# A change to a kernel

A Trainium2 kernel in raw Bass. Each change is traced through the code before it is run; then its result is given, and at the end why.

## The inputs

From the reference program:

~~~python
D_MODEL = 1024
BATCH = 1
SEQ = 1024
DEPTH = 2
GRID_W = 64
CTX_LEN = 256
N_MIXERS = 4
N_A = (DEPTH + 3) // N_MIXERS
N_B = (DEPTH + 2) // N_MIXERS
N_C = (DEPTH + 1) // N_MIXERS
N_D = DEPTH // N_MIXERS
EPS = 1e-6
ROPE_THETA = 10000.0
Q_BLOCK = 128
D_RNN = 1280
RG_BLOCKS = 8
RG_BW = D_RNN // RG_BLOCKS
RG_CONV = 4
RG_CONV_LEFT = 2
RG_C = 8.0
NA_HEADS = 16
NA_DH = D_MODEL // NA_HEADS
NA_KR = 8
NA_KC = 16
GQA_HEADS = 16
GQA_KV = 4
GQA_GROUP = GQA_HEADS // GQA_KV
GQA_DH = D_MODEL // GQA_HEADS
DIFF_HEADS = 8
DIFF_DH = D_MODEL // (2 * DIFF_HEADS)
D_FF = 2816
FFN_CONV = 3
kernel_name = 'hybrid_interleaved_diffusion_trunk'
_drawn_inputs = setup_inputs
def setup_inputs(seed: int = 0) -> dict:
    key = jax.random.key(seed)
    ks = iter(jax.random.split(key, 40))
    f32 = jnp.float32
    D = D_MODEL
    def nrm(shape, scale):
        return jax.random.normal(next(ks), shape, f32) * scale
    def gain(shape):
        return 1.0 + nrm(shape, 0.05)
    u = jax.random.uniform(next(ks), (N_A, 2, D_RNN), f32, 0.9, 0.999)
    return {
        'x': nrm((BATCH, SEQ, D), 1.0),
        'c': nrm((BATCH, D), 1.0),
        'ctx': nrm((BATCH, CTX_LEN, D), 1.0),
        'c_ctx': nrm((D,), 1.0),
        'mod_w': nrm((DEPTH, D, 6 * D), 0.5 * D ** -0.5),
        'mod_b': nrm((DEPTH, 6 * D), 0.02),
        'norm1_g': gain((DEPTH, D)),
        'norm2_g': gain((DEPTH, D)),
        'rg_w_in': nrm((N_A, D, 2 * D_RNN), D ** -0.5),
        'rg_conv_w': nrm((N_A, RG_CONV, D_RNN), RG_CONV ** -0.5),
        'rg_conv_b': nrm((N_A, D_RNN), 0.02),
        'rg_wa': nrm((N_A, 2, RG_BLOCKS, RG_BW, RG_BW), RG_BW ** -0.5),
        'rg_ba': nrm((N_A, 2, D_RNN), 0.02),
        'rg_wx': nrm((N_A, 2, RG_BLOCKS, RG_BW, RG_BW), RG_BW ** -0.5),
        'rg_bx': nrm((N_A, 2, D_RNN), 0.02),
        'rg_lam': jnp.log(u) - jnp.log1p(-u),
        'rg_w_out': nrm((N_A, D_RNN, D), D_RNN ** -0.5),
        'na_w_in': nrm((N_B, D, 3 * D), D ** -0.5),
        'na_rpb': nrm((N_B, NA_HEADS, 2 * NA_KR - 1, 2 * NA_KC - 1), 0.1),
        'na_w_out': nrm((N_B, D, D), D ** -0.5),
        'gqa_w_in': nrm((N_C, D, (GQA_HEADS + 2 * GQA_KV) * GQA_DH), D ** -0.5),
        'gqa_q_norm': gain((N_C, GQA_DH)),
        'gqa_k_norm': gain((N_C, GQA_DH)),
        'gqa_w_out': nrm((N_C, GQA_HEADS * GQA_DH, D), (GQA_HEADS * GQA_DH) ** -0.5),
        'diff_w_in': nrm((N_D, D, 3 * D), D ** -0.5),
        'diff_lq1': nrm((N_D, DIFF_DH), 0.1),
        'diff_lk1': nrm((N_D, DIFF_DH), 0.1),
        'diff_lq2': nrm((N_D, DIFF_DH), 0.1),
        'diff_lk2': nrm((N_D, DIFF_DH), 0.1),
        'diff_subln_g': gain((N_D, 2 * DIFF_DH)),
        'diff_w_out': nrm((N_D, D, D), D ** -0.5),
        'ffn_w_up': nrm((DEPTH, D, 2 * D_FF), D ** -0.5),
        'ffn_conv_w': nrm((DEPTH, FFN_CONV, 2 * D_FF), FFN_CONV ** -0.5),
        'ffn_conv_b': nrm((DEPTH, 2 * D_FF), 0.02),
        'ffn_w_down': nrm((DEPTH, D_FF, D), D_FF ** -0.5),
        'final_g': gain((D,)),
    }
def setup_inputs(seed=0):
    import zlib
    import numpy as np
    out = dict(_drawn_inputs(seed))
    spreads = {}
    factors = {'norm2_g': 2.751,
     'rg_conv_b': 2.989,
     'rg_ba': 31.759,
     'rg_bx': 8.0,
     'na_rpb': 41.196,
     'ffn_conv_b': 7.325}
    for name, (base, spread) in spreads.items():
        noise = np.random.default_rng([zlib.crc32(name.encode()), seed]).standard_normal(out[name].shape)
        drawn = base * np.exp(spread * noise) if base else spread * noise
        out[name] = jnp.asarray(drawn.astype(out[name].dtype))
    for name, factor in factors.items():
        out[name] = (out[name] * factor).astype(out[name].dtype)
    return out
~~~

## The kernel

This version passes the check below. Parts that the changes do not touch are left out, as marked.

~~~python
from contextlib import ExitStack
import concourse.bass as bass
from concourse import mybir
F32 = mybir.dt.float32
F32R = mybir.dt.float32r
ALU = mybir.AluOpType
ACT = mybir.ActivationFunctionType
AX_X = mybir.AxisListType.X
ds = bass.ds
P = 128
D = 1024
SEQ = 1024
# ... lines 13 to 18 left out
HALF = KR // 2
# ... lines 20 to 529 left out
        nc.vector.tensor_tensor(m.diag_p[:, 0:n // P, :], m.ident[:, :].unsqueeze(1).to_broadcast([P, n // P, P]),
                                root.unsqueeze(2).to_broadcast([P, n // P, P]), ALU.mult).then_inc(self.diagonal, 1)
    def spread(self, pe, c):
        nc, m = self.nc, self.m
        n = self.pieces[c][1]
        pe.wait_ge(self.diagonal, c + 1)
        b = self.BANKS[c] * BANK
        nc.tensor.matmul(m.ps[:, b:b + n], m.ones[:, :], m.diag_p[:, 0:n // P, :], start=True, stop=True).then_inc(self.spread_done, 1)
    def rstd(self, c):
        b = self.BANKS[c] * BANK
        return self.m.ps[:, b:b + self.pieces[c][1]]
    def place(self, q):
        c, k = divmod(q, KD)
        at, n = self.pieces[c]
        return c, k, at, n, 0 if at < SEQ else 1
    def z_high(self, act, q):
        m = self.m
        c, k, at, n, s = self.place(q)
        act.wait_ge(self.scaled, q + 1)
        self.nc.scalar.activation(m.zH[:, k, at:at + n], self.ztmp[:, q % 2, 0:n], ACT.Identity,
                                  bias=m.mod[:, self.l, s, self.shift + k:self.shift + k + 1]).then_inc(self.high, 1)
    def z(self, dve, q):
        nc, m = self.nc, self.m
        if q < self.n * KD:
            c, k, at, n, s = self.place(q)
            dve.wait_ge(self.spread_done, c + 1)
            if q >= 2:
                dve.wait_ge(self.low, q - 1)
            nc.vector.scalar_tensor_tensor(out=self.ztmp[:, q % 2, 0:n], in0=m.res[:, k, at:at + n], scalar=m.gain[:, self.l, self.which, s, k:k + 1],
                                           in1=self.rstd(c), op0=ALU.mult, op1=ALU.mult).then_inc(self.scaled, 1)
        if q > 0:
            c, k, at, n, s = self.place(q - 1)
            dve.wait_ge(self.high, q)
            nc.vector.scalar_tensor_tensor(out=m.zL[:, k, at:at + n], in0=self.ztmp[:, (q - 1) % 2, 0:n],
                                           scalar=m.mod[:, self.l, s, self.shift + k:self.shift + k + 1],
                                           in1=m.zH[:, k, at:at + n].bitcast(F32), op0=ALU.add, op1=ALU.subtract).then_inc(self.low, 1)
    def wait_z(self, pe, c, k):
        pe.wait_ge(self.low, c * KD + k + 1)
def piece_steps(nc, m, bank, c, at, n, k, wH, wL):
    for i, (w, z) in enumerate(((wH, m.zH), (wH, m.zL), (wL, m.zH))):
        last = nc.tensor.matmul(m.ps[:, (bank + c) * BANK:(bank + c) * BANK + n], w[:, k * P:(k + 1) * P], z[:, k, at:at + n],
                                start=(k == 0 and i == 0), stop=(k == KD - 1 and i == 2))
    return last
def product(nc, ps, slot, ntok, wH, wL, rH, rL, K, wait_input=None):
    last = None
    for k in range(K):
        if wait_input is not None:
            wait_input(k)
        for i, (w, r) in enumerate(((wH, rH), (wH, rL), (wL, rH))):
            for c, n in chunks(ntok):
                last = nc.tensor.matmul(ps[:, slot * SLOT + c:slot * SLOT + c + n], w(k), r(k)[:, c:c + n],
                                        start=(k == 0 and i == 0), stop=(k == K - 1 and i == 2))
    return last
def taps(nc, dve, order, dst, src, ws, ntok):
    for shift, w in ws:
        for a, b in segs(ntok):
            lo, hi = max(a, a - shift), min(b, b - shift)
            order(nc.vector.scalar_tensor_tensor(out=dst[:, lo:hi], in0=src[:, lo + shift:hi + shift], scalar=w, in1=dst[:, lo:hi],
                                                 op0=ALU.mult, op1=ALU.add))
def rglru(nc, m, nxt):
    t, sem, ps = m.t, m.sem, m.ps
    raw_in = [sem(f"rg_raw_in{i}") for i in range(3)]
    z_mid_act, z_mid_dve, z_high, z_low, spilled = [sem("rg_" + n) for n in ("z_mid_act", "z_mid_dve", "z_high", "z_low", "spilled")]
    PIECES = chunks(TOK)
    NQ = len(PIECES) * KD
    MADE = 2
    w_high, w_ready = sem("rg_w_high"), sem("rg_w_ready")
    unit_done, psum_free = sem("rg_unit_done"), [sem("rg_psum_free0"), sem("rg_psum_free1")]
    x_mid, taps_order, x_conv, x_high, x_ready, stack_in = [sem("rg_" + n) for n in ("x_mid", "taps_order", "x_conv", "x_high", "x_ready", "stack_in")]
    tanh_done, rest_done, whole_x, gated = [sem("rg_" + n) for n in ("tanh_done", "rest_done", "whole_x", "gated")]
    a_ready, t2_ready, root_ready = [sem("rg_" + n) for n in ("a_ready", "t2_ready", "root_ready")]
    dir_order, scans, summed, g_ready, y_ready, y_out = [sem("rg_" + n) for n in ("dir_order", "scans", "summed", "g_ready", "y_ready", "y_out")]
    mod_in, mod_used, mod_row, mod_T, mod_copied = [sem("rg_" + n) for n in ("mod_in", "mod_used", "mod_row", "mod_T", "mod_copied")]
    z_used, bias_made = sem("rg_z_used"), sem("rg_bias_made")
    y_product, y_high, last_y = [sem("rg_" + n) for n in ("y_product", "y_high", "last_y")]
    part = Bag()
    KINDS = ("r0", "i0", "r1", "i1")
    GATES = ("i0", "i1", "r0", "r1")
    NB = HALF - 1
    REM = HALF - 1
# ... lines 610 to 620 stand in the diff
            else:
                units += [("g", 1, b), ("g", 1, REM)]
    U = {unit: n for n, unit in enumerate(units)}
    blocks = []
    for kind, h, j in units:
        if kind in "xg":
            blocks.append((kind, h, j))
        elif kind == GATES[0]:
            blocks += [("main", h, j), ("stack", h, j)]
    B = {block: n for n, block in enumerate(blocks)}
    BLOCK_DMAS = [{"main": 4, "stack": 12}.get(kind, 1 if j < REM else NB) for kind, h, j in blocks]
    LAST_USE = [U[("o", h, j)] if kind in ("main", "stack") else U[(kind, h, j)] for kind, h, j in blocks]
    X_ORDER = [(h, j) for kind, h, j in units if kind == "x"]
    G_ORDER = [(h, j) for kind, h, j in units if kind == "g"]
    MOD_UNITS = [("x", 0, REM), ("x", 0, 0), ("x", 0, 1), ("g", 0, 0), ("x", 0, 2), ("g", 0, 1), ("x", 0, 3), ("g", 0, 2),
                 ("g", 0, 3), ("x", 1, 0), ("g", 0, REM), ("x", 1, 1), ("g", 1, 0), ("x", 1, 2), ("g", 1, 1), ("x", 1, 3)]
    assert len(MOD_UNITS) == 2 * KD
    def raw_count(n):
        return 16 * sum(BLOCK_DMAS[q] for q in range(n % 3, n + 1, 3) if q >= MADE)
    def chain_at(h, b, d):
        return 2 * (HALF * h + b) + d
    def tile(h, j):
        return HALF * h + j
    def xn(h, j):
        return X_ORDER.index((h, j))
    def gn(h, j):
        return G_ORDER.index((h, j))
    def src_of(unit):
        s = U[unit] % 2 * SLOT
        return ps[:, s:s + TOK]
    def xbuf(j):
        return m.xr[:, :] if j == REM else m.x[:, :]
    def xhigh(j):
        return m.xrH[:, :] if j == REM else m.xH[:, :]
    def xlow(j):
        return m.xrL[:, :] if j == REM else m.xL[:, :]
    def gate_tile(b, kind):
        i = KINDS.index(kind)
        return m.RT[i][:, :] if b == REM else m.T[:, i, :]
    def decay(b):
        return m.A2[:, :] if b == REM else m.A[:, :]
    def decay_of(h, b, d):
        return m.A3[:, :] if (h, b, d) == (1, REM, 1) else decay(b)
    def sum_of(b):
        return m.RT[1][:, :] if b == REM else m.A[:, :]
    def gate_out(h, b):
        return m.GG2[:, :] if (h, b) == (1, REM) else m.GG[:, :]
    def sync(sp):
        for n, (kind, h, j) in enumerate(blocks):
            s = n % 3
            if n < MADE:
                continue
            if n == MADE + 2:
                for k in range(KD):
                    sp.dma_start(m.xT[k], m.res[:, k, :]).then_inc(spilled, 16)
            if n >= 3 + MADE:
                sp.wait_ge(w_ready, n - 2 - MADE)
            if kind in "xg":
                load_rows(sp, m, w_in, m.wraw[:, s, :], kind, h, j, raw_in[s])
            else:
                wide = m.wraw[:, s, 0:4 * P].rearrange("p (d g c) -> p g d c", d=2, g=2)
                narrow = m.wraw[:, s, 4 * P:4 * RG_BW].rearrange("p (d g c) -> p g d c", d=2, g=2)
                rows = [(slice(0, P), slice(0, P))] if kind == "main" else [(slice(RB * i, RB * i + RB), slice(P, RG_BW)) for i in range(3)]
                for g, name in enumerate("ri"):
                    w = gate_w[name][:, NB * h + j].rearrange("d r c -> r d c")
                    for to, of in rows:
                        sp.dma_start(wide[to, g], w[of, :, 0:P]).then_inc(raw_in[s], 16)
                        sp.dma_start(narrow[to, g], w[of, :, P:RG_BW]).then_inc(raw_in[s], 16)
    def gpsimd(gp):
        def modulation(q):
            if q >= 2 * KD:
                return
            if q > 0:
                gp.wait_ge(mod_used, q)
            gp.dma_start(m.modw[:, :], mod_w[q % KD * P:(q % KD + 1) * P, MODG + q // KD * MODG:MODG + (q // KD + 1) * MODG]).then_inc(mod_in, 16)
        def stack(h, b):
            gp.wait_ge(x_ready, xn(h, REM) + 1)
            if b > 0:
                gp.wait_ge(unit_done, U[("o", h, b - 1)] + 1)
            elif h > 0:
                gp.wait_ge(scans, 2 * HALF * h)
            for i, part in enumerate((m.xrH, m.xrL, m.xrH)):
                gp.dma_start(m.xS[RB * i:RB * i + RB, :], part[RB * b:RB * b + RB, :]).then_inc(stack_in, 16)
        def whole(h, b):
            gp.wait_ge(x_ready, xn(h, b) + 1)
            if b == REM:
                gp.wait_ge(unit_done, U[("o", h, NB - 1)] + 1)
            elif tile(h, b) > 0:
                gp.wait_ge(y_ready, tile(h, b))
            nc.gpsimd.tensor_tensor(decay(b), xhigh(b).bitcast(F32), xlow(b).bitcast(F32), ALU.add).then_inc(whole_x, 1)
        def store(h, b):
            n = tile(h, b)
            gp.wait_ge(y_ready, n + 1)
            gp.dma_start(m.yT[n], m.GG[:, :]).then_inc(y_out, 16)
        def bias_rows(n):
            for q in range(8 * n, 8 * n + 8):
                gp.dma_start(m.biasT[:, q:q + 1, :, :].rearrange("h a r c -> h (a r) c"), m.rpbT[:, :, GW - 1 - q:2 * GW - 1 - q]).then_inc(bias_made, 16)
        modulation(0)
# ... lines 719 to 721 left out
        for h in range(2):
            for b in range(NB):
                whole(h, b)
                if b + 1 < NB:
# ... lines 726 to 729 left out
                bias_rows(NB * h + b)
                if (h, b) != (1, NB - 1):
# ... lines 732 to 741 left out
    def tensor(pe):
# ... lines 743 to 763 left out
        for u, unit in enumerate(units):
# ... lines 765 to 771 left out
            if kind in "xg":
                n = B[unit]
                pe.wait_ge(w_ready, n + 1 - MADE)
                wH, wL = m.wH[:, n % 3, :], m.wL[:, n % 3, :]
                if u + 1 == len(units):
# ... lines 777 to 780 left out
            else:
                n = B[("main", h, j)]
                if kind == GATES[0]:
                    pe.wait_ge(w_ready, n + 2 - MADE)
                    pe.wait_ge(x_ready, xn(h, j) + 1)
                    pe.wait_ge(stack_in, 48 * (NB * h + j + 1))
# ... lines 787 to 794 left out
            if unit in MOD_UNITS:
                q = MOD_UNITS.index(unit)
# ... lines 797 to 843 left out
    def scalar(act):
        def split(n):
            if n >= len(blocks):
                return
            act.wait_ge(raw_in[n % 3], raw_count(n))
            if n >= 3:
                act.wait_ge(unit_done, LAST_USE[n - 3] + 1)
            kind = blocks[n][0]
            if kind in "xg":
                nc.scalar.activation(m.wH[:, n % 3, :], m.wraw[:, n % 3, :], ACT.Copy).then_inc(w_high, 1)
            else:
                rows = P if kind == "main" else 3 * RB
                nc.scalar.activation(m.wH[0:rows, n % 3, 0:4 * RG_BW], m.wraw[0:rows, n % 3, 0:4 * RG_BW], ACT.Copy).then_inc(w_high, 1)
        def conv(h, j):
# ... lines 858 to 860 left out
            elif tile(h, j) > 0 and j < REM:
                prior = (h, j - 1) if j > 0 else (h - 1, NB - 1)
# ... lines 863 to 867 left out
            split(B[("x", h, j)] + 3)
        def high(h, j):
            act.wait_ge(x_conv, xn(h, j) + 1)
            nc.scalar.activation(xhigh(j), xbuf(j), ACT.Copy).then_inc(x_high, 1)
        def gelu(h, j):
            act.wait_ge(unit_done, U[("g", h, j)] + 1)
            if (h, j) == (1, REM):
                act.wait_ge(whole_x, tile(1, NB - 1) + 1)
            else:
                act.wait_ge(y_out, 16 * tile(h, j))
            nc.scalar.activation(gate_out(h, j), src_of(("g", h, j)), ACT.Gelu_apprx_tanh).then_inc(g_ready, 1)
            act.wait_ge(g_ready, gn(h, j) + 1)
            act.nop().then_inc(psum_free[U[("g", h, j)] % 2], 1)
            split(B[("g", h, j)] + 3)
        def gates(h, b):
            prior = (h, b - 1) if b > 0 else (h - 1, NB - 1)
            for n, kind in enumerate(GATES):
                i = KINDS.index(kind)
                act.wait_ge(unit_done, U[(kind, h, b)] + 1)
                if kind == "i1" and tile(h, b) > 0:
                    act.wait_ge(scans, chain_at(*prior, 1) + 1)
                if kind == "r0" and tile(h, b) > 0:
                    act.wait_ge(summed, tile(*prior) + 1)
                nc.scalar.activation(m.T[:, i, :], src_of((kind, h, b)), ACT.Tanh, scale=0.5,
                                     bias=lrucol(m, 4 if kind[0] == "i" else 3, KR * int(kind[1]) + tile(h, b))).then_inc(tanh_done, 1)
                act.wait_ge(tanh_done, 4 * (NB * h + b) + n + 1)
                act.nop().then_inc(psum_free[U[(kind, h, b)] % 2], 1)
        def rest(h, b):
            act.wait_ge(unit_done, U[("o", h, b)] + 1)
            if b == 0 and h > 0:
                act.wait_ge(y_ready, HALF * h)
            split(B[("main", h, b)] + 3)
            src = src_of(("o", h, b))
            rows = slice(RB * b, RB * b + RB)
            for i, kind in enumerate(KINDS):
                nc.scalar.activation(m.RT[i][rows, :], src[RB * i:RB * i + RB, :], ACT.Tanh, scale=0.5,
                                     bias=lrucol(m, 4 if kind[0] == "i" else 3, KR * int(kind[1]) + tile(h, REM))[rows, :]).then_inc(rest_done, 1)
            act.wait_ge(rest_done, 4 * (NB * h + b) + 4)
            act.nop().then_inc(psum_free[U[("o", h, b)] % 2], 1)
            split(B[("stack", h, b)] + 3)
        def exponents(h, b, d):
            decays(h, b, d)
            squares(h, b, d)
        def decays(h, b, d):
            n = chain_at(h, b, d)
            i = KR * d + tile(h, b)
            tr, a = gate_tile(b, KINDS[2 * d]), decay_of(h, b, d)
            if b == REM:
                act.wait_ge(rest_done, 4 * NB * (h + 1))
            if (h, b, d) == (1, REM, 1):
                act.wait_ge(whole_x, tile(1, NB - 1) + 1)
            else:
                act.wait_ge(gated, 2 * tile(h, b) + 2)
                if d == 1:
                    act.wait_ge(scans, n)
            nc.scalar.activation(a, tr, ACT.Exp, scale=lrucol(m, 2, i), bias=lrucol(m, 2, i)).then_inc(a_ready, 1)
        def squares(h, b, d):
            n = chain_at(h, b, d)
            i = KR * d + tile(h, b)
            tr = gate_tile(b, KINDS[2 * d])
            act.wait_ge(a_ready, n + 1)
            nc.scalar.activation(tr, tr, ACT.Tanh, scale=lrucol(m, 0, i), bias=lrucol(m, 0, i)).then_inc(t2_ready, 1)
        def root(h, b, d):
            n = chain_at(h, b, d)
            tr = gate_tile(b, KINDS[2 * d])
            act.wait_ge(t2_ready, n + 1)
            nc.scalar.activation(tr, tr, ACT.Sqrt).then_inc(root_ready, 1)
        def last_high(j):
            act.wait_ge(y_product, 1 if j < REM else 2)
            act.wait_ge(scans, chain_at(1, NB - 1, 1) + 1 if j < REM else chain_at(1, REM, 0) + 1)
            nc.scalar.activation(m.yH8[:, :] if j < REM else m.yH9[:, :], gate_out(1, j), ACT.Copy).then_inc(y_high, 1)
        z_mid(act, 1)
        for q in range(0, READY, 2):
            z_high_part(act, q)
            if q + 3 < READY:
                z_mid(act, q + 3)
            z_high_part(act, q + 1)
            if q == NQ // 2:
                split(MADE)
        for q in range(READY, NQ):
            z_high_part(act, q)
        act.wait_ge(spilled, 16 * KD)
        conv(0, REM)
# ... lines 951 to 956 stand in the diff
                exponents(h, b, 0)
                root(h, b, 0)
                rest(h, b)
                if (h, b) == (1, NB - 1):
                    nxt.w_high(act, 1)
                    nxt.w_high(act, 0)
                else:
                    exponents(h, b, 1)
                if b + 1 < NB:
# ... lines 966 to 972 stand in the diff
                    root(0, b, 1)
                    root(0, REM, 0)
                    high(1, REM)
                    gelu(0, b)
                    exponents(0, REM, 1)
                    root(0, REM, 1)
                    conv(1, 0)
                    high(1, 0)
                    gelu(0, REM)
                else:
                    decays(1, b, 1)
                    decays(1, REM, 0)
                    decays(1, REM, 1)
                    squares(1, b, 1)
                    squares(1, REM, 0)
                    squares(1, REM, 1)
                    nxt.high(act, 0)
                    nxt.high(act, 1)
                    gelu(1, b)
                    nxt.high(act, 2)
                    gelu(1, REM)
                    nxt.w_high(act, 2)
                    root(1, b, 1)
                    root(1, REM, 0)
                    root(1, REM, 1)
                    for k in range(3, KD):
                        nxt.high(act, k)
                    last_high(b)
                    last_high(REM)
    def vector(dve):
        to = Order(dve, taps_order)
        do = Order(dve, dir_order)
        def split(n):
            if n >= len(blocks):
                return
            s = n % 3
            dve.wait_ge(w_high, n + 1 - MADE)
            kind = blocks[n][0]
            if kind in "xg":
                nc.vector.tensor_tensor(m.wL[:, s, :], m.wraw[:, s, :], m.wH[:, s, :].bitcast(F32), ALU.subtract).then_inc(w_ready, 1)
            elif kind == "main":
                nc.vector.tensor_tensor(m.wL[:, s, 0:4 * RG_BW], m.wraw[:, s, 0:4 * RG_BW], m.wH[:, s, 0:4 * RG_BW].bitcast(F32), ALU.subtract).then_inc(w_ready, 1)
            else:
                part = slice(2 * RB, 3 * RB)
                nc.vector.tensor_tensor(m.wH[part, s, 0:4 * RG_BW], m.wraw[part, s, 0:4 * RG_BW], m.wH[part, s, 0:4 * RG_BW].bitcast(F32),
                                        ALU.subtract).then_inc(w_ready, 1)
        def conv(h, j):
            u = U[("x", h, j)]
            i = tile(h, j)
            dve.wait_ge(x_mid, xn(h, j) + 1)
            taps(nc, dve, to, xbuf(j), src_of(("x", h, j)), [(-2, vcol(m, "rg_conv_w", i)), (-1, vcol(m, "rg_conv_w", KR + i)),
                                                             (1, vcol(m, "rg_conv_w", 3 * KR + i))], TOK)
            dve.nop().then_inc(psum_free[u % 2], 1)
            dve.nop().then_inc(x_conv, 1)
            split(B[("x", h, j)] + 3)
        def low(h, j):
            dve.wait_ge(x_high, xn(h, j) + 1)
            nc.vector.tensor_tensor(xlow(j), xbuf(j), xhigh(j).bitcast(F32), ALU.subtract).then_inc(x_ready, 1)
        def gate_x(h, b, d):
            ti = gate_tile(b, KINDS[2 * d + 1])
            if b == REM:
                dve.wait_ge(rest_done, 4 * NB * (h + 1))
            else:
                dve.wait_ge(tanh_done, 4 * (NB * h + b) + d + 1)
            dve.wait_ge(whole_x, tile(h, b) + 1)
            nc.vector.scalar_tensor_tensor(out=ti, in0=ti, scalar=1.0, in1=decay(b), op0=ALU.add, op1=ALU.mult).then_inc(gated, 1)
        def prepare(h, b, d):
            tr = gate_tile(b, KINDS[2 * d])
            dve.wait_ge(root_ready, chain_at(h, b, d) + 1)
            do(nc.vector.scalar_tensor_tensor(out=tr, in0=decay_of(h, b, d), scalar=1.0, in1=tr, op0=ALU.add, op1=ALU.mult))
        def scan(h, b, d):
            tr, ti, a = gate_tile(b, KINDS[2 * d]), gate_tile(b, KINDS[2 * d + 1]), decay_of(h, b, d)
            dve.wait_ge(gated, 2 * tile(h, b) + d + 1)
            do(nc.vector.tensor_tensor(ti, ti, tr, ALU.mult))
            if d == 0:
                do(nc.vector.tensor_tensor_scan(out=tr[:, SEQ:TOK], data0=a[:, SEQ:TOK], data1=ti[:, SEQ:TOK],
                                                initial=0.0, op0=ALU.mult, op1=ALU.add))
                nc.vector.tensor_tensor_scan(out=tr[:, 0:SEQ], data0=a[:, 0:SEQ], data1=ti[:, 0:SEQ],
                                             initial=tr[:, TOK - 1:TOK], op0=ALU.mult, op1=ALU.add).then_inc(scans, 1)
            else:
                nc.vector.tensor_tensor_scan(out=tr[:, ::-1], data0=a[:, ::-1], data1=ti[:, ::-1],
                                             initial=0.0, op0=ALU.mult, op1=ALU.add).then_inc(scans, 1)
        def total(h, b):
            dve.wait_ge(scans, chain_at(h, b, 1) + 1)
            nc.vector.tensor_tensor(sum_of(b), gate_tile(b, "r0"), gate_tile(b, "r1"), ALU.add).then_inc(summed, 1)
        def output(h, b):
            dve.wait_ge(summed, tile(h, b) + 1)
# ... lines 1060 to 1066 stand in the diff
                                    (m.yH8 if j < REM else m.yH9)[:, :].bitcast(F32), ALU.subtract).then_inc(last_y, 1)
        def mod_columns(g):
            dve.wait_ge(mod_T, g + 1)
            for s in range(2):
                mod_add(nc, m, 0, s, 2 * KD * g + 2 * KD).then_inc(mod_copied, 1)
        def mod_sum(g):
            dve.wait_ge(mod_used, KD * (g + 1))
            nc.vector.tensor_copy(m.modrow[:, :], ps[:, MACC:MACC + BANK]).then_inc(mod_row, 1)
        z_mid_by_dve(dve, 0)
        z_mid_by_dve(dve, 2)
        for q in range(0, READY, 2):
            z_low_part(dve, q)
            if q + 4 < READY:
                z_mid_by_dve(dve, q + 4)
            z_low_part(dve, q + 1)
            if q == NQ // 2:
                split(MADE)
        z_mid_by_dve(dve, READY)
        for q in range(READY, NQ):
            if q + 1 < NQ:
                z_mid_by_dve(dve, q + 1)
            z_low_part(dve, q)
        conv(0, REM)
# ... lines 1090 to 1095 stand in the diff
                gate_x(h, b, 1)
                prepare(h, b, 0)
                scan(h, b, 0)
                split(B[("main", h, b)] + 3)
                split(B[("stack", h, b)] + 3)
                if (h, b) == (1, NB - 1):
                    gate_x(1, REM, 0)
                    gate_x(1, REM, 1)
                if b + 1 < NB:
                    conv(h, b + 1)
                    prepare(h, b, 1)
                    low(h, b + 1)
                    scan(h, b, 1)
                    total(h, b)
                    output(h, b)
                elif h == 0:
                    mod_sum(0)
                    gate_x(0, REM, 0)
                    gate_x(0, REM, 1)
                    conv(1, REM)
                    prepare(0, b, 1)
                    scan(0, b, 1)
                    total(0, b)
                    prepare(0, REM, 0)
                    scan(0, REM, 0)
                    low(1, REM)
                    output(0, b)
                    mod_columns(0)
                    prepare(0, REM, 1)
                    scan(0, REM, 1)
                    total(0, REM)
                    conv(1, 0)
                    low(1, 0)
                    output(0, REM)
                else:
                    nxt.w_low(dve, 1)
                    nxt.w_low(dve, 0)
                    mod_sum(1)
                    nxt.low(dve, 0)
                    nxt.low(dve, 1)
                    nxt.low(dve, 2)
                    mod_columns(1)
                    nxt.w_low(dve, 2)
                    prepare(1, b, 1)
                    scan(1, b, 1)
                    total(1, b)
                    nxt.low(dve, 3)
                    prepare(1, REM, 0)
                    scan(1, REM, 0)
                    nxt.low(dve, 4)
                    output(1, b)
                    nxt.low(dve, 5)
                    prepare(1, REM, 1)
                    scan(1, REM, 1)
                    nxt.low(dve, 6)
                    last_low(b)
                    nxt.low(dve, 7)
                    total(1, REM)
                    output(1, REM)
                    last_low(REM)
        dve.wait_ge(mod_copied, 4)
        for s in range(2):
            nc.vector.scalar_tensor_tensor(out=m.gain[:, 0, 1, s, :], in0=m.mod[:, 0, s, 4 * KD:5 * KD], scalar=1.0,
                                           in1=vcol(m, "norm2_g", 0, KD), op0=ALU.add, op1=ALU.mult).then_inc(mod_copied, 1)
            nc.vector.tensor_scalar(m.gate[:, s, :], m.mod[:, 0, s, 2 * KD:3 * KD], 0.5, None, ALU.mult).then_inc(mod_copied, 1)
        dve.wait_ge(mod_copied, 8)
    part.z_used, part.psum_free, part.unit_done, part.y_out, part.w_ready = z_used, psum_free, unit_done, y_out, w_ready
    part.mod_used, part.mod_copied = mod_used, mod_copied
    part.blocks, part.free_counts, part.whole_x, part.last_y = len(blocks) - MADE, (len(units) + 1) // 2, whole_x, last_y
    part.last_units = U[("o", 1, NB - 1)], U[("g", 1, NB - 1)], U[("g", 1, REM)]
    part.bias_made = bias_made
    part.sync, part.gpsimd, part.tensor, part.scalar, part.vector = sync, gpsimd, tensor, scalar, vector
    return part
def lrucol(m, row, i):
    return m.lru[:, row, i:i + 1]
def rg_out(nc, m, norm, nxt):
    sem, ps = m.sem, m.ps
    K = KR
    w = m.t["rg_w_out"][0]
    y_in = [sem(f"p0_y_in{k}") for k in range(KD)]
# ... lines 1176 to 1243 left out
    def w_high_of(act, mt):
# ... lines 1245 to 1248 left out
        elif mt == 1:
            act.wait_ge(rg.unit_done, rg.last_units[0] + 1)
            act.wait_ge(rg.whole_x, KR)
        elif mt == 2:
# ... lines 1253 to 1557 left out
def ffn(nc, m, l, ntok, norm, tail, nxt):
# ... lines 1559 to 1601 left out
        before = 2 if s == 0 else 1
# ... lines 1603 to 1759 left out
    def scalar(act):
        def split(first, i, u0, k, n=1):
            for k in range(k, k + n):
                s = slot(first, k)
                act.wait_ge(raw_in[s], raw_count(first, i, k))
                if first and k < 3:
                    act.wait_ge(part.prev.piece_done, norm.n)
                else:
                    act.wait_ge(unit_done, u0 + (k - 2 if first else [1, 9, 9, 10, 11, 12][k - 3]))
                nc.scalar.activation(m.wH[:, place(s), :], m.wraw[:, place(s), :], ACT.Copy).then_inc(w_high, 1)
        def rest_of_norm():
            q = 6 if norm.n == 3 else 3
            norm.z_high(act, q)
            split(True, 0, 0, 1)
            norm.root(act, norm.n - 1)
            for q in range(q + 1, norm.n * KD):
                norm.z_high(act, q)
                if q == 11:
                    split(True, 0, 0, 2)
# ... lines 1779 to 1820 left out
        def after(first, i, u0, k):
            if i == NG - 1 and k >= 8:
                return
            split(first, i, u0, k)
# ... lines 1825 to 1857 left out
    def vector(dve):
        def split(first, i, b0, k, n=1):
            for k in range(k, k + n):
                s = slot(first, k)
                dve.wait_ge(w_high, b0 + k + 1)
                nc.vector.tensor_tensor(m.wL[:, place(s), :], m.wraw[:, place(s), :], m.wH[:, place(s), :].bitcast(F32), ALU.subtract).then_inc(w_ready, 1)
        def after(first, i, b0, k):
            if i == NG - 1 and k >= 8:
                return
            split(first, i, b0, k)
        def rest_of_norm():
            q = 6 if norm.n == 3 else 4
            norm.z(dve, q)
            split(True, 0, 0, 1)
# ... lines 1872 to 1876 left out
            for q in range(q, norm.n * KD + 1):
                norm.z(dve, q)
                if q == 12:
                    split(True, 0, 0, 2)
# ... lines 1881 to 2029 left out
def attention(nc, m, norm):
# ... lines 2031 to 2143 left out
    def tensor(pe):
# ... lines 2145 to 2154 left out
        def scores(i, r):
# ... lines 2156 to 2159 left out
            elif g >= 1:
# ... lines 2161 to 2260 left out
    def split(act, n):
        b = n % 3
        act.wait_ge(raw_in[n % 2], 16 * (n // 2 + 1))
        if n == 0:
            act.wait_ge(part.prev.unit_done, LAST_UNIT)
        elif n < 3:
            act.wait_ge(part.prev.item_done, 3 * KD)
        else:
            act.wait_ge(qkv_done, n - 2)
        nc.scalar.activation(m.wH[:, place(b), :], m.wraw[:, place(n % 2), :], ACT.Copy).then_inc(w_high, 1)
    def early_scalar(act):
        split(act, 0)
    def scalar(act):
# ... lines 2274 to 2292 left out
        split(act, 1)
# ... lines 2294 to 2296 left out
        for q in range(7, norm.n * KD):
            norm.z_high(act, q)
            if q == 12:
                split(act, 2)
        act.wait_ge(spilled, 16 * (KD - HELD))
        for i in range(NP):
# ... lines 2303 to 2317 left out
            for r in range(NR):
# ... lines 2319 to 2325 left out
                if r in SPLIT_AT and i + 1 < NP:
                    split(act, 3 * i + 3 + SPLIT_AT.index(r))
# ... lines 2328 to 2479 left out
~~~

## The check

Each version is built for the chip and then run in the instruction-level simulator with its race detector on. The run must end, and the outputs must be finite and agree with the reference within bounds. A version can fail by a data race, a semaphore race, a deadlock, NaN or inf, wrong values, a read of memory that it has not written, or a refusal by the build. The simulator fills memory that was never written with NaN and refuses most reads of bytes that still belong to an earlier tile.

## Change 1, to the kernel above

~~~diff
--- before.py
+++ after.py
@@ -610,11 +610,13 @@
     w_in = t["rg_w_in"][0].rearrange("(k p) n -> p k n", p=P)
     mod_w = t["mod_w"][0]
     gate_w = {"r": t["rg_wa"][0], "i": t["rg_wx"][0]}
-    units = [("x", 0, REM), ("x", 0, 0)]
+    units = [("x", 0, REM), ("x", 0, 0), ("g", 0, 0)]
     for h in range(2):
         for b in range(NB):
             units += [(kind, h, b) for kind in GATES] + [("o", h, b)]
-            if b + 1 < NB:
+            if (h, b) == (0, 0):
+                units += [("x", 0, 1)]
+            elif b + 1 < NB:
                 units += [("x", h, b + 1), ("g", h, b)]
             elif h == 0:
                 units += [("x", 1, REM), ("g", 0, b), ("x", 1, 0), ("g", 0, REM)]
@@ -951,6 +953,7 @@
         high(0, REM)
         conv(0, 0)
         high(0, 0)
+        gelu(0, 0)
         for h in range(2):
             for b in range(NB):
                 gates(h, b)
@@ -966,7 +969,8 @@
                     conv(h, b + 1)
                     root(h, b, 1)
                     high(h, b + 1)
-                    gelu(h, b)
+                    if (h, b) != (0, 0):
+                        gelu(h, b)
                 elif h == 0:
                     conv(1, REM)
                     exponents(0, REM, 0)
@@ -1060,7 +1064,8 @@
             dve.wait_ge(g_ready, gn(h, b) + 1)
             y = gate_out(h, b)
             nc.vector.tensor_tensor(y, sum_of(b), y, ALU.mult).then_inc(y_product if (h, b) in ((1, NB - 1), (1, REM)) else y_ready, 1)
-            split(B[("g", h, b)] + 3)
+            if (h, b) != (0, 0):
+                split(B[("g", h, b)] + 3)
         def last_low(j):
             dve.wait_ge(y_high, 1 if j < REM else 2)
             nc.vector.tensor_tensor(m.yL8[:, :] if j < REM else m.yL9[:, :], gate_out(1, j),
@@ -1090,6 +1095,7 @@
         low(0, REM)
         conv(0, 0)
         low(0, 0)
+        split(B[("g", 0, 0)] + 3)
         for h in range(2):
             for b in range(NB):
                 gate_x(h, b, 0)
~~~

### Trace

**Step 1. The hunks.**
- Hunk 1 moves unit ("g",0,0) from after ("x",0,1) to index 2. This alters `units`, `U`, `blocks`, `B`, `BLOCK_DMAS`, `LAST_USE`, the PSUM slot of some units (`U % 2`) and the weight slot of some blocks (`n % 3`).
- Hunk 2 adds `gelu(0, 0)` on ScalarE after `high(0, 0)`. It touches `m.GG`, `g_ready`, `psum_free` and `split`.
- Hunk 3 skips the old `gelu(0, 0)` in the loop.
- Hunk 4 skips the `split` in `output(0, 0)`.
- Hunk 5 adds `split(B[("g", 0, 0)] + 3)` on VectorE after `low(0, 0)`.

**Step 2. Unit numbers.** D_RNN is 1280, so the ten column tiles give KR = 10, HALF = 5, NB = 4 and REM = 4.
- Before: x0R 0, x00 1, i0 2, i1 3, r0 4, r1 5, o00 6, x01 7, g00 8, then i0 of (0,1) is 9.
- After: x0R 0, x00 1, g00 2, i0 3, i1 4, r0 5, r1 6, o00 7, x01 8, then i0 of (0,1) is 9.

From unit 9 onward nothing moves, and the total is unchanged, so `free_counts` and `last_units` keep their values.

**Step 3. Block numbers.**
- Before: x0R 0, x00 1, main00 2, stack00 3, x01 4, g00 5, main01 6.
- After: x0R 0, x00 1, g00 2, main00 3, stack00 4, x01 5, main01 6.

main and stack stay adjacent, so `pe.wait_ge(w_ready, n + 2 - MADE)` still covers both: n = 3 gives 3, which is the split of block 4. `raw_count` gives 16 for block 2 (one DMA), 64 for block 3 (four), 192 for block 4 (twelve) and 16 + 16 = 32 for block 5. These match what `sync` issues on each `raw_in[s]`.

**Step 4. Does the sequence of splits stay in block order on both engines?**
- ScalarE: `split(MADE)` is 2, `conv(0, REM)` 3, `conv(0, 0)` 4, the new gelu 5, `rest(0, 0)` 6 and 7, `conv(0, 1)` 5 + 3 = 8, and `rest(0, 1)` 9 and 10.
- VectorE: 2, 3, 4, the added call 5, then 6 and 7 after `scan(0, 0, 0)`, 8 in `conv(0, 1)`, then 9.

Both sequences are contiguous. For block 5, ScalarE waits `LAST_USE[2] + 1` = 3, which is g00 itself, and `gelu` has already waited for that. Block 6 waits `U[o00] + 1` = 8, and it is split in `rest(0, 0)` after that same wait. The splits raise no objection.

**Step 5. PSUM slots.** Slot 0 carries u0, u2 (g00), u4, u6, u8 (x01), and slot 1 carries u1, u3, u5, u7, u9. Each unit has one release: `dve.nop()` in `conv` for an x unit, `act.nop()` in `gelu`, `gates` or `rest` for the others. The added gelu releases u2 before `gates(0, 0)` needs u4 in slot 0. The ScalarE consuming order g00, i0, i1, r0, r1, o, x01 equals the TensorE order. The tensor wait itself is in lines 765 to 771, left out.

**Step 6. `m.GG` written early.** `gelu(0, 0)` waits `y_out` for 16 * 0 = 0, and `gn(0, 0)` is 0 both before and after. The reader `output(0, 0)` waits `g_ready` 1, and `gelu(0, 1)` waits `y_out` 16. No printed line touches `m.GG` sooner. Whether the prelude borrows its bytes is not printed.

**Step 7. Block 2 is now 1024 columns wide instead of 640.** It is loaded without a wait into `m.wraw[:, 2, :]` and split at q == NQ // 2 in the norm. Whether columns 640 to 1023 of slot 2 are still lent to the prelude is decided by allocation lines left out. This stays open.

**Step 8. The modulation side job.** `MOD_UNITS` is not in the diff. It reads x0R, x00, x01, g00, x02, g01, x03, g02, and so on. In the passing code TensorE meets x0R, x00, x01, g00, x02, g01, which is exactly the list's order, with q = 0, 1, 2, 3, 4, 5. `q = MOD_UNITS.index(unit)` gives in the new order:
- u0 x0R: q = 0
- u1 x00: q = 1
- u2 g00: q = 3
- u8 x01: q = 2
- u14 x02: q = 4

So TensorE now asks for piece 3 before piece 2. What does the producer allow?

**Step 9. The producer.** `modulation(q)` on GpSimd does `gp.wait_ge(mod_used, q)`, then one DMA into the single buffer `m.modw[:, :]`, `.then_inc(mod_in, 16)`. The pieces are therefore strictly serial:
- DMA 0 gives `mod_in` 16.
- After `mod_used` 1, DMA 1 gives 32.
- After `mod_used` 2, DMA 2 gives 48.
- DMA 3, which gives 64, needs `mod_used` 3.

`mod_sum` waits `mod_used` for `KD * (g + 1)`, so there is one increment per piece. At u2 TensorE has used pieces 0 and 1, and `mod_used` is at most 2. `mod_in` can therefore reach 48 and no more.

**Step 10. The consumer.** Its wait is in lines left out. The printed protocol fixes what it must be for the old code: piece q may be read only after q + 1 DMAs, hence `mod_in` at 16 * (q + 1). The Trainium skill's DMA page says only the full increment of 16 means the data has landed, so 64 is needed for the fourth piece. The only number computed beside it is q from the list. For g00, q = 3 and the level is 64.

TensorE at u2 then waits for 64. GpSimd's fourth DMA waits for `mod_used` 3, which would come only from TensorE past that wait. This is a closed cycle. ScalarE is drawn in when it next needs a unit behind the stuck queue, and VectorE follows it.

**Step 11. Could a different form of the wait escape?** A wait that counts modulation pieces in execution order would ask for 48 at g00. DMA 2 then holds rows of piece 2 of mod_w. The list position would not select wrong rows if the stationary column went by the same counter, but the printed q is the index in the list. If that q indexes the conditioning column while the wait does not, column 3 would multiply the rows of piece 2 and the values would be wrong. Neither reading of q leaves this order harmless, except one where q is merely a membership test, and the name being bound makes that unlikely.

**Step 12. Remaining waits.** `stack(0, 1)` waits `unit_done` for `U[o00] + 1` = 8, `whole(0, 0)` waits `x_ready` 2, and `gates` count `tanh_done` per gate. None depends on the place of g00.

**Step 13. Weighing.** The block, split and slot arithmetic follows the moved unit correctly. The handwritten `MOD_UNITS` does not: g00 at position 3 is reached third, and the one-buffer handshake `mod_used`/`mod_in` cannot deliver the fourth piece before the third is consumed. Under the wait that protocol requires, this stops on every schedule, early in the mixer. Wrong values come second, if the hidden wait is not by q, and a prelude overlap in slot 2 comes third. The forecast is a deadlock between TensorE and the GpSimd modulation loads.

Verdict before the run: it deadlocks (chance of passing: 5 in 100).

### Result

The version deadlocked.

~~~text
DeadlockException: Deadlock detected!
simulate(): machine quiescent with 22 timeline(s) still parked — deadlock:
  Core 0: PE waits for PL, PL waits for PE.
  Core 0: PE is stuck at I-2085 (Matmult, kernel.py:245): rg_mod_in (Sem235) is 32 and must be >= 64. PL I-1156 (DMACopy, kernel.py:697) would add 16, but comes 3 instructions after I-1152, where PL is stuck; 13 more instructions would add to it.
  Core 0: PL is stuck at I-1152 (DMACopy, kernel.py:705): rg_unit_done (Sem213) is 3 and must be >= 8. PE I-2104 (Matmult, kernel.py:795) would add 1, but comes 17 instructions after I-2085, where PE is stuck; 56 more instructions would add to it.
  Core 0: DVE is stuck at I-17189 (EventSemaphore, just before kernel.py:1042): rg_tanh_done (Sem222) is 0 and must be >= 1. ACT I-15127 (Activation, kernel.py:893) would add 1, but ACT is stuck at it; 31 more instructions would add to it.
  Core 0: ACT is stuck at I-15127 (Activation, kernel.py:893): rg_unit_done (Sem213) is 3 and must be >= 4. PE I-2104 (Matmult, kernel.py:795) w
~~~

## Trying a fix

Steps 9 and 10 found it: `rg_mod_in` must be 64 for g00's q = 3. The level is 32, not 48, because `stack(0, 1)`, stuck wanting `rg_unit_done` 8 (o00), precedes the third load. Swapping x01 and g00 therefore fails; piece 3 needs a unit after x01.

~~~diff
--- before.py
+++ after.py
@@ -635,5 +635,5 @@
     X_ORDER = [(h, j) for kind, h, j in units if kind == "x"]
     G_ORDER = [(h, j) for kind, h, j in units if kind == "g"]
-    MOD_UNITS = [("x", 0, REM), ("x", 0, 0), ("x", 0, 1), ("g", 0, 0), ("x", 0, 2), ("g", 0, 1), ("x", 0, 3), ("g", 0, 2),
+    MOD_UNITS = [("x", 0, REM), ("x", 0, 0), ("x", 0, 1), ("i0", 0, 1), ("x", 0, 2), ("g", 0, 1), ("x", 0, 3), ("g", 0, 2),
                  ("g", 0, 3), ("x", 1, 0), ("g", 0, REM), ("x", 1, 1), ("g", 1, 0), ("x", 1, 2), ("g", 1, 1), ("x", 1, 3)]
     assert len(MOD_UNITS) == 2 * KD
~~~

Unit i0 of (0,1), number 9, follows x01 at 8 and precedes x02, so pieces run 0, 1, 2, 3, 4. By then o00, g00 and x01 are done, which frees `stack(0, 1)` and lets `store(0, 0)` finish. The list keeps sixteen entries, and the membership test covers gate units. Risks remain in the left-out modulation lines and in the prelude's possible use of slot 2 or `m.GG`, which the deadlock may have hidden. Chance of passing: 77 in 100.

The patched version passed the check.

The run confirms that piece 3 can ride on i0 of (0,1); the patched version was not run on a chip. This cures the fault. It gives up pairing piece 3 with g00, so that piece now also sits behind i0's `stack_in` wait. "piece 3 needs a unit after x01" holds only while x01 keeps piece 2. "Swapping x01 and g00 therefore fails" was reasoned, not run. No other printed list shows the slip.

## Why change 1 failed

The rule comes from the code and the message: the k-th modulation unit must not come before any unit that Pool waits for, directly or through another engine, ahead of the k-th DMA, and the entries of `MOD_UNITS` must stand in the order in which `units` runs them. It may be the awaited unit itself: `rg_unit_done` already counts g00 while TensorE is stuck at g00's piece.

Before the change both held. The third modulation unit was x01, u7, after o00 at u6, so Pool's wait ahead of that piece did not depend on that piece. A chip would hang too, since these semaphore waits can never be met.

The trace in hindsight. The forecast was right; steps 8 to 10 decided it, though the wait that held Pool was another than the one they named.

Step 9, "`mod_in` can therefore reach 48 and no more": it reaches 32. Step 10, "GpSimd's fourth DMA waits for `mod_used` 3", is true of the code, but Pool never gets there; it is held earlier, waiting for `rg_unit_done` 8. Step 12, "None depends on the place of g00": `stack(0, 1)`'s wait for 8, which that step itself computed, is half of the cycle.

The consumer's wait in step 10 rested on left-out lines; the message's 64 confirms it. Step 11 lets a wait for 48 at g00 pass, and excepts a `q` that is merely a membership test as harmless: with `rg_mod_in` stopped at 32, a wait for 48 would have hung as well. DMA 2 was not issued, and the wrong-values doubt is closed. The patched version keeps the wider block 2 and the early gelu, so the doubts of steps 6 and 7 did not fail there.

To carry over. When a unit moves in a schedule, check every handwritten list indexed by unit for order, and follow the producer's queue: a wait that stands ahead of the awaited DMA may need a later unit of the blocked engine.
